# Two-layer transformer backbone: pooling mixer, grouped attention, convolved gated feed-forward

A Trainium2 kernel in Tile, and a series of changes to it. Each change is traced through the code, then its result is given.

The kernel keeps the token tiles and most working buffers at fixed offsets of one SBUF arena through `at`, and each bank of `psum` is a slice of one tile. Many matrix products run on the tensor engine as three products of high and low halves (`mm3`), while the vector, scalar and GpSimd engines make the operands and the vector and scalar engines evacuate the results. The attention loop runs `NTOT` = 160 iterations and calls the function that `extra` holds for an iteration, which builds layer 1's modulation units 3 to 5. In those units `ada_op` multiplies a weight row on GpSimd (a unit's first row straight into `accs[4]`), `ada_add` adds the other rows into `accs[4]`, and the functions of `ada_reduce` sum over partitions, transpose into `mod` and, for unit 5, store a row in `row_d`. The framework orders accesses to the same bytes in the order in which the code issues them, so the iteration numbers in `extra` decide what each buffer holds.

## The inputs

The reference program's inputs, by name, type and shape:

~~~text
x: float32 [1, 1024, 1024]
c: float32 [1, 1024]
ctx: float32 [1, 256, 1024]
c_ctx: float32 [1024]
ada_w: float32 [2, 1024, 6144]
ada_b: float32 [2, 6144]
norm_w: float32 [2, 2, 1024]
pool_w: float32 [1, 4, 256, 256]
pool_b: float32 [1, 1024]
pool_scale: float32 [1, 1024]
attn_w_qkv: float32 [1, 1024, 1536]
attn_q_gain: float32 [1, 128]
attn_k_gain: float32 [1, 128]
attn_w_o: float32 [1, 1024, 1024]
ret_w_in: float32 [0, 1024, 6144]
ret_decay_logit: float32 [0, 2, 4]
ret_gn_w: float32 [0, 2048]
ret_w_out: float32 [0, 2048, 1024]
ffn_w_up: float32 [2, 1024, 5632]
ffn_conv_w: float32 [2, 3, 5632]
ffn_conv_b: float32 [2, 5632]
ffn_w_down: float32 [2, 2816, 1024]
~~~

## The kernel

This version passes the check below. Parts that the changes do not touch are left out, as marked.

~~~python
from contextlib import ExitStack
import numpy as np
import concourse.bass as bass
import concourse.tile as tile
from concourse import mybir
from concourse.masks import make_identity
from concourse._compat import with_exitstack
F32 = mybir.dt.float32
F32R = mybir.dt.float32r
AF = mybir.ActivationFunctionType
ALU = mybir.AluOpType
AX = mybir.AxisListType
PSUM = bass.MemoryType.PSUM
DRAM = bass.MemoryType.DRAM
P = 128
D = 1024
KT = D // P
LAT = 1024
CTX = 256
TOK = LAT + CTX
NT = TOK // P
NLT = LAT // P
DFF = 2816
NJ = DFF // P
HEADS = 8
KVH = 2
HD = 128
EPS = 1e-6
GRID_W = 64
ROPE_THETA = 10000.0
WINDOWS = (2, 4, 8, 16)
SEGS = ((0, LAT), (LAT, CTX))
HEAP = 216
TM = 176
BAND = sum(P + w - 1 for w in WINDOWS)
BOFF = [sum(P + v - 1 for v in WINDOWS[:g]) for g in range(4)]
EOFF = [sum(v // 2 for v in WINDOWS[:g]) for g in range(4)]
EOFF += [sum(v // 2 for v in WINDOWS) + sum(v // 2 - 1 for v in WINDOWS[:g]) for g in range(4)]
EDGE = sum(v - 1 for v in WINDOWS)
# ... lines 40 to 53 left out
        def block(q, count):
            inside = (p >= q - h) & (p < q + h)
            return inside * (np.float32(1) / count.astype(np.float32)) - (p == q).astype(np.float32)
# ... lines 57 to 64 left out
def backbone(ctx: ExitStack, tc: tile.TileContext, io, out: bass.AP):
# ... lines 66 to 69 left out
    dram = ctx.enter_context(tc.tile_pool(name="dram", bufs=1, space=DRAM))
    x1_d = dram.tile([TOK, D], F32, name="x1_d")
    x2_d = dram.tile([LAT, D], F32, name="x2_d")
    g0_d = dram.tile([NJ, P, TOK], F32, name="g0_d")
    row_d = dram.tile([4, D], F32, name="row_d")
    nc.alloc_sbuf_tensor("arena", [P, HEAP * 256], F32)
    arena0 = nc.sbuf_base - HEAP * 1024
    cp = ctx.enter_context(tc.tile_pool(name="const", bufs=1))
    pp = ctx.enter_context(tc.tile_pool(name="psum", bufs=1, space=PSUM))
    ident = cp.tile([P, P], F32, name="ident")
    ones = cp.tile([P, 2, 32], F32, name="ones")
    c_t = cp.tile([P, KT, 32], F32, name="c_t")
    cols = cp.tile([P, 160], F32, name="cols")
    conv = [cp.tile([P, 4, 2 * NJ], F32, name=f"conv{l}") for l in range(2)]
    gain = cp.tile([P, 2, HD], F32, name="gain")
    mod = cp.tile([P, 2, 6, 2, KT], F32, name="mod")
    eps = cp.tile([P, 1], F32, name="eps")
    mixa = cp.tile([P, 2, KT], F32, name="mixa")
    mixb = cp.tile([P, 2, KT], F32, name="mixb")
    st = cp.tile([P, 4, 16], F32, name="st")
    hs = cp.tile([P, 4, 4, 8], F32, name="hs")
    stt = cp.tile([P, 8, 4], F32, name="stt")
    placed = {}
    psum = pp.tile([P, 8 * 512], F32, name="psum")
    def at(kb, *shape, r=False):
        n, o = int(np.prod(shape)), int(round(kb * 1024))
        key = o, n, r
        if key not in placed:
            placed[key] = nc.alloc_sbuf_tensor_at(
                f"a{o}_{n}{'r' if r else ''}", [P, n], F32R if r else F32, offset=arena0 + o).ap()
        v = placed[key]
        if len(shape) == 2:
            v = v.rearrange("p (a b) -> p a b", b=shape[1])
        elif len(shape) == 3:
            v = v.rearrange("p (a b c) -> p a b c", b=shape[1], c=shape[2])
        return v
    class Ring:
        def __init__(self, items):
            self.items, self.n = list(items), 0
        def __call__(self):
            self.n += 1
            return self.items[(self.n - 1) % len(self.items)]
    def bank(b):
        return psum[:, b * 512 : (b + 1) * 512]
    tm_lat, tm_ctx = at(TM, NLT, D), at(TM + 4 * NLT, NT - NLT, D)
    def tm(i, *cut):
        v = tm_lat[:, i] if i < NLT else tm_ctx[:, i - NLT]
        return v[:, cut[0] : cut[1]] if cut else v
    def tm_pair(i):
        return tm_lat[:, i : i + 2] if i < NLT else tm_ctx
# ... lines 120 to 125 left out
    def split(hi, lo, src, lo_eng=None):
        nc.scalar.copy(hi, src)
        (lo_eng or nc.gpsimd).tensor_tensor(out=lo, in0=src, in1=hi.bitcast(F32), op=ALU.subtract)
    def mm3(ps, lh, ll, rh, rl, first, last, shared=False):
        nc.tensor.matmul(ps, lh, rh, start=first, stop=False, skip_group_check=shared)
        nc.tensor.matmul(ps, lh, rl, start=False, stop=False, skip_group_check=shared)
        nc.tensor.matmul(ps, ll, rh, start=False, stop=last, skip_group_check=shared)
    def rstd_a(ss, n_mean, r):
        nc.scalar.activation(r, ss, AF.Sqrt, scale=1.0 / n_mean, bias=eps)
# ... lines 135 to 140 left out
    def rstd_from(ss, n_mean, m, r, t):
        rstd_a(ss, n_mean, r)
        rstd_b(ss, n_mean, m, r, t)
    todo = []
    def on(t, *fns):
        for fn in fns:
            todo.append((t, len(todo), fn))
# ... lines 148 to 187 left out
    tenant = {}
    def queue(key, kb, fn):
        loads.append((tenant.get(kb), fn))
        tenant[kb] = key
    def pump(key=None):
        used.add(key)
        while loads and loads[0][0] in used:
            loads.pop(0)[1]()
    def queue_ada(n, kb):
        def fn():
            u, k = units0[n // KT], n % KT
            loaded[n] = at(kb, D)
            nc.sync.dma_start(loaded[n], ada_w[0, k * P : (k + 1) * P, u * D : (u + 1) * D])
        queue(n, kb, fn)
    def pw_in():
        for g in range(4):
            nc.sync.dma_start(pwr[:, g], io["pool_w"][0, g].rearrange("(k p) c -> p k c", p=P))
# ... lines 205 to 208 left out
    def rows_in(src, a, b):
        pt, n = one(), b - a
        nc.tensor.transpose(pt[:, 0:n], src[0:n], ident[0:n, 0:n])
        nc.vector.tensor_copy(cols[:, a:b], pt[:, 0:n])
    def silu_c():
        nc.scalar.activation(c_t[:, :, 0], cols[:, 0:8], AF.Silu)
        nc.scalar.activation(c_t[:, :, 1], cols[:, 8:16], AF.Silu)
    def rows_in2():
# ... lines 217 to 219 left out
        for l in range(2):
# ... lines 221 to 223 left out
            nc.vector.tensor_copy(conv[l], pt[:, 0:176].rearrange("p (t k) -> p t k", t=4))
    def to_row(src, n, r, ps, stg):
        nc.tensor.transpose(ps[0 : n * KT, 0:P], src, ident)
        nc.vector.tensor_copy(stg[0 : n * KT], ps[0 : n * KT, 0:P])
        nc.sync.dma_start(row_d[r : r + n].rearrange("s (k p) -> (s k) p", p=P), stg[0 : n * KT])
    def row_in(dst, r):
        nc.sync.dma_start(dst, row_d[r : r + 1].partition_broadcast(P).rearrange("p a b -> p (a b)"))
    def ada_mm(n):
# ... lines 232 to 236 left out
        pump(n)
    def turned_rows(row, pt):
        for b in range(2):
            nc.tensor.transpose(pt[:, b * P : (b + 1) * P], row[:, b * P : (b + 1) * P], ident)
        return pt[:, 0:256].rearrange("p (b j r) -> p b j r", b=2, j=4)
    def ada_row(row=None):
        row = arow0() if row is None else row
        nc.vector.tensor_copy(row, bank(7)[:, 0:256])
        arows.append(row)
    arows = []
    def ada_turn(u, pt):
        ptv = turned_rows(arows.pop(), pt)
        bias = adab[0][:, u * 8 : u * 8 + 8].rearrange("p (j b) -> p b j", b=2)
        for s in range(2):
            nc.vector.tensor_tensor(
                out=mod[:, 0, u, s].rearrange("p (j b) -> p b j", b=2), in0=ptv[:, :, :, s], in1=bias, op=ALU.add)
    def scale_cols(l, sub, streams):
        for s in range(streams):
            m = mod[:, l, 3 * sub + 1, s]
            nc.vector.scalar_tensor_tensor(
                out=m, in0=m, scalar=1.0, in1=normw[:, l, sub], op0=ALU.add, op1=ALU.mult)
# ... lines 258 to 264 left out
    def rstd_of(a, b):
        rstd_from(ss[:, a:b], D, mm_[:, a:b], rs[:, a:b], tt_[:, a:b])
    def make_bands():
        o = 0
        for v in (1, 2):
            eng = nc.vector if v == 1 else nc.gpsimd
            eng.tensor_copy(bands[v], bands[0])
            for g, w in enumerate(WINDOWS):
                n = w // 2 if v == 1 else w // 2 - 1
                q = BOFF[g] + (w // 2 - 1 if v == 1 else P)
# ... lines 275 to 277 left out
    def scale_band(i):
        v = 1 if i in (0, NLT) else 2 if i in (NLT - 1, NT - 1) else 0
        nc.vector.tensor_scalar(out=scaled[i], in0=bands[v], scalar1=rs[:, i : i + 1], scalar2=1.0,
                                op0=ALU.mult, op1=ALU.mult)
    def window(kt, o, n):
# ... lines 283 to 288 left out
        for i in tiles:
            first = i * P - w // 2 + 1
            a, b = max(first, o), min(i * P + P + w // 2, o + n)
            if a < b:
                parts.append((i, a, b, BOFF[g] - first))
        ps = one()
        for q, (i, a, b, sh) in enumerate(parts):
            nc.tensor.matmul(ps[:, a - o : b - o], tm(i, kt * P, (kt + 1) * P), scaled[i][:, a + sh : b + sh],
                             start=q == 0, stop=q == len(parts) - 1, skip_group_check=True)
        hi, lo = (d[:, o : o + n] for d in dts[kt])
        split(hi, lo, ps[:, 0:n], nc.vector)
    def fold_scale(s, kt):
        g, b = divmod(kt, 2)
        hi, lo, a = pwl[s][0][:, g, b], pwl[s][1][:, g, b], mod[:, 0, 1, s, kt : kt + 1]
        nc.scalar.activation(hi, pwr[:, g, b], AF.Copy, scale=a)
        nc.vector.scalar_tensor_tensor(out=lo, in0=pwr[:, g, b], scalar=a, in1=hi.bitcast(F32),
                                       op0=ALU.mult, op1=ALU.subtract)
    pairs = Ring(psum[:, q * D : (q + 1) * D] for q in range(2))
    def mix_cols():
        for s in range(2):
            nc.vector.tensor_tensor(out=mixa[:, s], in0=mod[:, 0, 2, s], in1=poolscale, op=ALU.mult)
    def spread(dst, col):
        y = ys()
# ... lines 312 to 326 left out
    def mix_out(i, eng):
        y = ys()
        nc.vector.tensor_tensor(out=y, in0=mixps.pop(i), in1=mixrow[int(i >= NLT)], op=ALU.mult)
        eng.tensor_tensor(out=tm(i), in0=tm(i), in1=y, op=ALU.add)
    zs = at(152, KT, 32)
    def shift_a():
        nc.gpsimd.memset(zs, 0.0)
        for s in range(2):
            sh = mod[:, 0, 0, s]
            for g, w in enumerate(WINDOWS):
                k2 = slice(2 * g, 2 * g + 2)
                nc.vector.tensor_scalar(out=zs[:, k2, s], in0=sh[:, k2], scalar1=float(w), scalar2=1.0 / w,
# ... lines 339 to 352 left out
    def add_bias(i, eng):
        eng.tensor_tensor(out=tm(i), in0=tm(i), in1=brow[int(i >= NLT)], op=ALU.add)
    def square2(i):
        square(i, xh2[i], True)
    def keep(i):
        nc.sync.dma_start(x1_d[i * P : (i + 1) * P], tm(i))
# ... lines 359 to 363 left out
    def arrive(n):
        return 20.9 + 1.46 * n + 3 * (n > KT) - 0.4 * max(0, n - 15)
    raw_kb = (160, 164, 168, 172)
    tenant.update({kb: "windows" for kb in (112, 116)})
    slots = 2 * (raw_kb + (96, 100, 104, 108)) + 2 * (raw_kb + (104, 108, 112, 116)) + 2 * raw_kb
    for n in range(5 * KT):
# ... lines 370 to 389 left out
    for n in range(5 * KT):
        on(arrive(n), lambda n=n: ada_mm(n))
    for q, u in enumerate(units0[:5]):
        t = arrive(KT * q + 7) + 0.1
        on(t, ada_row)
# ... lines 395 to 408 left out
    on(arrive(31) + 1.5, lambda: scale_cols(0, 1, 2))
    for n, i in enumerate((0, 1, 8, 9, 2, 3, 4, 5, 6, 7)):
        t = 48 + 3.5 * n
        on(t, lambda i=i: mix(i))
        t = max(t + 3, 53 + 2.4 * n)
        on(t, lambda i=i: mix_out(i, nc.gpsimd))
    for n, i in enumerate((8, 9, 0, 1, 2, 3, 4, 5, 6, 7)):
        t = max(54.5 + 3.5 * n, 70 + 1.2 * n)
        on(t, lambda i=i: add_bias(i, nc.vector), lambda i=i: keep(i))
# ... lines 418 to 429 left out
    def hl(kb, *shape):
        n = int(np.prod(shape)) / 256
        return at(kb, *shape, r=True), at(kb + n, *shape, r=True)
    def play(pe, acts):
        acts = sorted(acts, key=lambda a: a[0])
        t = n = 0
        for dur, fn in pe:
            while n < len(acts) and acts[n][0] <= t + 1e-6:
                acts[n][1]()
                n += 1
            fn()
            t += dur
        for _, fn in acts[n:]:
            fn()
    def span(pe):
        return sum(d for d, _ in pe)
    HK = KT // 2
# ... lines 447 to 454 left out
    def half_of(o, q):
        return tuple(h[:, q * HK : (q + 1) * HK] for h in h2[o])
    x0 = {1: half_of(0, 0), 2: half_of(0, 1), 3: half_of(512, 1), 5: t_sp[0], 6: t_sp[1], 7: t_sp[2], 4: t_sp[3]}
    slots = [(at(o, HK, P, r=True), at(o + 2, HK, P, r=True)) for o in (152, 156, 208, 212, 80, 84, 88, 92, 120, 124, 112, 116)]
    PLAIN = ("a11", "a12", "a21", "a22")
    OPS = ("a11", "s2", "a12", "s1", "s3", "s4", "a21", "a22")
    place = {(j, op): slots[4 * j + n] for j in range(2) for n, op in enumerate(PLAIN)}
    place.update({(j, op): slots[(8 * (j - 1) + n) % 12] for j in range(2, NJ) for n, op in enumerate(OPS)})
    sfa, sfb = at(128, HK, P), at(130, HK, P)
    s1c0, vsum0, rsum0 = [at(52, 512), at(132, 512)], at(48, 512), at(50, 512)
# ... lines 465 to 475 left out
        def tt(o, x, y, f):
            nc.gpsimd.tensor_tensor(out=o, in0=x, in1=y, op=f)
# ... lines 478 to 486 left out
    STEP = {1: "a11", 2: "a12", 3: "s4", 4: "a22", 5: "s1", 6: "s2", 7: "s3", "Ga": "a11", "Gb": "a12", "Va": "a21", "Vb": "a22"}
    def banks0(j):
        g = 2 * (j % 2)
        return {1: g, 2: g, 6: 6, 5: 6, 3: g + 1, 7: 4, 4: 4}
    def ctx_ps(j, value):
        if j > 1:
            return bank(7)[:, CTX * value : CTX * value + CTX]
        return bank(((6, 2), (4, 5))[j][value])[:, 0:CTX]
# ... lines 495 to 503 left out
        def mm(k):
            mm3(ps, wh[:, k], wl[:, k], xhi[:, k], xlo[:, k], first and not k, last_ and k == HK - 1, True)
# ... lines 506 to 508 left out
        def mm(k):
            wh, wl = place[j, PLAIN[2 * half + k // HK]]
            mm3(ps, wh[:, k % HK], wl[:, k % HK], h2[o][0][:, k], h2[o][1][:, k], not k, k == KT - 1)
        return [(T3, lambda k=k: mm(k)) for k in range(KT)]
    def plus(out_, ps, other):
        nc.vector.tensor_tensor(out=out_, in0=ps, in1=other, op=ALU.add)
    def conv_ops(l, j, half, dst, src, n):
        cv, f = conv[l], half * NJ + j
        def ident():
            nc.scalar.activation(dst, src, AF.Identity, scale=cv[:, 1, f : f + 1], bias=cv[:, 3, f : f + 1])
# ... lines 519 to 525 left out
    def timed(t, gaps, fns):
        return [(t + g, fn) for g, fn in zip(gaps, fns)]
    def gated(j, c0, c1, a):
        n = c0.shape[1]
        nc.vector.tensor_tensor(out=c1, in0=c0, in1=c1, op=ALU.mult)
        nc.sync.dma_start(g0_d[j][:, a : a + n], c1)
    def ctx_acts(j, tg, tv):
        r = timed(tg, (0.1, 0.6, 1.0, 1.5), conv_ops(0, j, 0, csc[0], ctx_ps(j, 0), CTX))
        r += timed(tv, (0.1, 0.6, 1.0), conv_ops(0, j, 1, csc[1], ctx_ps(j, 1), CTX))
        return r + [(tv + 1.6, lambda: gated(j, *csc, LAT))]
# ... lines 536 to 541 left out
    def up0_acts(j, end):
# ... lines 543 to 545 left out
        t21 = max(end[j, 4] + 0.05, t12 + 2.85)
        tg = max(t21 + 4.1, end.get((j + 1, 6), 0) + 0.1)
        sums = [
            (end[j, 1] - 0.06, lambda: nc.scalar.copy(s1c0[j % 2], b0)),
            (end[j, 6], lambda: plus(vsum0, bx, s1c0[j % 2])),
# ... lines 551 to 554 left out
        ]
        return sums + lat_acts(j, t12, t21, tg) + ctx_acts(j, end[j, "Gb"], end[j, "Vb"])
    def queue_up(j):
        for p in range(2):
            def fn(p=p):
                wr0[j, p] = at(raw_kb[2 * (j % 2) + p], KT, P)
                c = p * DFF + j * P
                nc.sync.dma_start(wr0[j, p], w_up0[:, :, c : c + P])
            queue((j, p), raw_kb[2 * (j % 2) + p], fn)
    queue_up(0)
    for n in range(5 * KT, 6 * KT):
# ... lines 566 to 575 left out
    on(84, lambda: made(0, ("a21", "a22"), (1,)))
    for _, _, fn in sorted(todo, key=lambda e: e[:2]):
        fn()
    def turn_h2(o, kt, pt):
        n = 512 if o < LAT else CTX
# ... lines 581 to 583 left out
        s = 0 if o < LAT else 1
        sc, sh = mod[:, 0, 4, s, kt : kt + 1], mod[:, 0, 3, s, kt : kt + 1]
        hi, lo = (h[:, kt] for h in h2[o])
        f = feat0[o][:, kt] if o < LAT else hfr()
# ... lines 588 to 594 left out
    def ada_last(k):
        ada_mm(5 * KT + k)
        if k == KT - 1:
            ada_row(at(144, 256))
# ... lines 599 to 603 left out
    def t0_hi(m):
        nc.scalar.copy(t_sp[m][0], t_f32[m])
    def t0_lo(m):
        nc.vector.tensor_tensor(out=t_sp[m][1], in0=t_f32[m], in1=t_sp[m][0].bitcast(F32), op=ALU.subtract)
# ... lines 608 to 610 left out
    ada5 = [(0.5, lambda k=k: ada_last(k)) for k in range(KT)]
    ada5_rows = [(0.2, lambda: ada_turn(5, bank(7)[:, 256:512])), (0.1, lambda: to_row(mod[:, 0, 5], 2, 0, bank(7), at(145, P)))]
    pe, end, use = turns[:3], {}, {}
    rest = turns[3:]
    def put(items, j=None, p=None, every=0, also=()):
        also = list(also)
        t0 = span(pe)
        for n, item in enumerate(items):
            pe.append(item)
            if every and rest and n % every == every - 1:
                pe.append(rest.pop(0))
            if also:
                pe.append(also.pop(0))
        t1 = span(pe) + 0.05
        if p is not None:
            end[j, p] = t1
            if j:
                op = STEP[p]
                use[j, op] = min(t0, use.get((j, op), (t0,))[0]), t1
    for p in ("Ga", "Va", "Gb", "Vb"):
        put(step0(0, p), 0, p, every=2)
# ... lines 632 to 655 left out
    acts += [(t_lat + 0.01 * q, lambda q=q: t0_subs(q)) for q in range(HK)]
    acts += [(t_lat + 2 + n, lambda m=m: t0_hi(m)) for n, m in enumerate((1, 0, 2, 3))]
    acts += [(t_lat + 6 + n, lambda m=m: t0_lo(m)) for n, m in enumerate((1, 0, 2, 3))]
    for j, t in ((0, end0), (1, end1)):
        acts += ctx_acts(j, end[j, "Gb"], end[j, "Vb"]) + lat_acts(j, t - 0.7 + 1.3 * j, t - 0.7, t + 4 + 1.2 * j)
    acts += [(t_raw + 0.1 * n, lambda op=op: w0_make(1, op)) for n, op in enumerate(PLAIN)]
    t_made = 0
    for j in range(2, NJ):
        if j < last:
            acts.append((max(t_made, use[j, "a11"][0] - 9) + 0.01, lambda j=j: w0_load(j + 1)))
        for n, op in enumerate(OPS):
            old = [e for e in use if place[e] is place[j, op] and e[0] < j]
            t = max([use[e][1] for e in old] + [use[j, op][0] - 9, t_made + 0.02, end0 + (5 if n > 1 else 0) if j == 2 else 0])
            t_made = t
            acts.append((t, lambda j=j, op=op: w0_make(j, op)))
        made_at = {**(made_at if j > 2 else {}), j: t_made}
    for j in range(2, NJ):
# ... lines 673 to 682 left out
    def d0_wload(n):
        if n < len(seq0):
            dw_raw[n] = raw()
            nc.sync.dma_start(dw_raw[n], io["ffn_w_down"][0, seq0[n][1] * P : (seq0[n][1] + 1) * P])
# ... lines 687 to 705 left out
    def d0_next(n):
        d0_split(n)
        d0_wload(n + 4)
        d0_gload(n + 4)
# ... lines 710 to 714 left out
            c = half * 512
            mm3(bank(BANKS0[i][half]), gh[:, a * P : (a + 1) * P], gl[:, a * P : (a + 1) * P], wh[:, c : c + 512],
                wl[:, c : c + 512], f == 0, f == last)
        return [(T3, lambda half=half: mm(half)) for half in range(2)]
    xin0 = {}
    def x0_get(i):
        xin0[i] = x0_in()
        nc.sync.dma_start(xin0[i], x1_d[i * P : (i + 1) * P])
    def d0_out(i, half):
        c = half * 512
        v = tm(i, c, c + 512)
        nc.vector.tensor_tensor(out=v, in0=bank(BANKS0[i][half]), in1=g2rows[int(i >= NLT)][:, c : c + 512], op=ALU.mult)
        nc.vector.tensor_tensor(out=v, in0=v, in1=xin0[i][:, c : c + 512], op=ALU.add)
    rows = {2: 2, 5: 3}
    accs = [at(32 + 4 * s, D) for s in range(4)] + [at(92, D)]
    arow = [[at(o + 4 * q, D) for q in range(2)] for o in (48, 84)]
    ada_list = [(u, k) for u in range(6) for k in range(KT)]
    ADA0 = 3 * KT
    small = Ring((None,))
    def acc_of(u, s):
        return accs[2 * u + s if u < 2 else 0 if u == 2 else 4]
    def ada_row1(n):
        return arow[n >= ADA0][n % 2]
    def ada_load(n):
        u, k = ada_list[n]
        nc.sync.dma_start(ada_row1(n), ada_w[1, k * P : (k + 1) * P, u * D : (u + 1) * D])
    def ada_op(n):
        u, k = ada_list[n]
        streams = 2 if u < 2 else 1
        def op(s):
            acc, cc, wt = acc_of(u, s), c_t[:, k, s : s + 1], ada_row1(n)
            if n < ADA0 and k == 0:
                nc.vector.tensor_scalar(out=acc, in0=wt, scalar1=cc, scalar2=None, op0=ALU.mult)
            elif n < ADA0:
                nc.vector.scalar_tensor_tensor(out=acc, in0=wt, scalar=cc, in1=acc, op0=ALU.mult, op1=ALU.add)
            else:
                nc.gpsimd.tensor_scalar(out=wt if k else acc, in0=wt, scalar1=cc, scalar2=1.0, op0=ALU.mult, op1=ALU.mult)
            if n >= ADA0 and k:
                return
            if s == streams - 1 and n + 2 not in (ADA0, ADA0 + 1, len(ada_list), len(ada_list) + 1):
                ada_load(n + 2)
        return [lambda s=s: op(s) for s in range(streams)]
    def ada_reduce(u):
        streams = 2 if u < 2 else 1
        av = [acc_of(u, s) for s in range(streams)]
        row = av[0][:, 0:256] if u < 3 else at(136, 256)
        bias = adab[1][:, u * 8 : u * 8 + 8].rearrange("p (j b) -> p b j", b=2)
        def add_up():
            ps = small()[:, 0:256]
            for s, acc in enumerate(av):
                for j in range(4):
                    nc.tensor.matmul(
                        ps[32 * j : 32 * j + 32], ones[:, s], acc[:, j * 256 : (j + 1) * 256],
                        start=s == 0, stop=s == streams - 1, tile_position=(0, 32 * j))
            nc.vector.tensor_copy(row, ps)
        def turn():
            ptv = turned_rows(row, small())
            for s in range(streams):
                nc.vector.tensor_tensor(out=mod[:, 1, u, s].rearrange("p (j b) -> p b j", b=2), in0=ptv[:, :, :, s],
                                        in1=bias, op=ALU.add)
            if u in (1, 4):
                scale_cols(1, u // 3, streams)
        r = [add_up, turn]
        if u in rows:
            r.append(lambda: to_row(mod[:, 1, u, 0], 1, rows[u], small(), av[0][:, 256 : 256 + P] if u < 3 else at(147, P)))
        return r
    NQKV = (HEADS + 2 * KVH) * HD
    w_qkv = io["attn_w_qkv"][0].rearrange("(k p) f -> p k f", p=P)
    wq = {2: hl(0, KT, 512), 0: hl(32, KT, 512), 1: (at(80, KT, 512, r=True), at(64, KT, 512, r=True))}
    h1s = [hl(148, KT, P), hl(96, KT, P)]
    xh_, xf_ = at(104, D), at(108, D)
    kth, ktl = hl(112, KVH, TOK)
    NH = HEADS + KVH
    qks = [at(132 + 5 * q, NH, HD) for q in (2, 0)]
    qtmp, qtmp7 = at(137, NH, HD), at(40, NH, HD)
    vlat, vc = at(TM + 32, NLT, KVH * HD), at(156, NT - NLT, KVH * HD)
    css = [at(158 + 0.5 * q, 2, 64) for q in range(2)]
    wraws = {}
    wq_raw = Ring(at(o, D) for o in (96, 100, 148, 152))
    def wq_load(cg, q):
        wt = (wq_raw if cg == 2 else raw)().rearrange("p (k f) -> p k f", k=2)
        nc.sync.dma_start(wt, w_qkv[:, 2 * q : 2 * q + 2, cg * 512 : (cg + 1) * 512])
        wraws[cg, q] = wt
    def wq_split(cg, q, eng=None):
        hi, lo = (w[:, 2 * q : 2 * q + 2] for w in wq[cg])
        split(hi, lo, wraws.pop((cg, q)), eng)
    def stream(i):
        return int(i >= NLT)
    def norm_a(i, xh):
        nc.scalar.activation(xh, tm(i), AF.Square, accum_out=st[:, 0, i : i + 1])
        rstd_a(st[:, 0, i : i + 1], D, st[:, 2, i : i + 1])
    def norm_b(i, xh):
        rstd_b(st[:, 0, i : i + 1], D, *(st[:, q, i : i + 1] for q in range(1, 4)))
        nc.scalar.activation(xh, tm(i), AF.Copy, scale=st[:, 2, i : i + 1])
    def turn_half(i, l, sub, hf, xh, f, pt, on_act=False):
        s = stream(i)
        for q in range(4):
            nc.tensor.transpose(pt[:, q * P : (q + 1) * P], xh[:, (4 * hf + q) * P : (4 * hf + q + 1) * P], ident)
        for q in range(4):
            kt = 4 * hf + q
            o, sc, sh = (f[:, kt * P : (kt + 1) * P], mod[:, l, 3 * sub + 1, s, kt : kt + 1],
                         mod[:, l, 3 * sub, s, kt : kt + 1])
            if on_act:
                nc.scalar.activation(o, pt[:, q * P : (q + 1) * P], AF.Identity, scale=sc, bias=sh)
            else:
                nc.vector.tensor_scalar(out=o, in0=pt[:, q * P : (q + 1) * P], scalar1=sc, scalar2=sh,
                                        op0=ALU.mult, op1=ALU.add)
    def turn_tile(i, l, sub, xh, f, hi, lo, banks, on_act=False):
        for hf in range(2):
            turn_half(i, l, sub, hf, xh, f, banks(), on_act)
        split(hi, lo, f.rearrange("p (k t) -> p k t", k=KT))
    def prep_a(i):
        if i < NLT:
            nc.sync.dma_start(x2_d[i * P : (i + 1) * P], tm(i))
        norm_a(i, xh_)
    def rope_in(i):
        nc.sync.dma_start(css[i % 2].rearrange("p a b -> p (a b)"), io["rope"][i * P : (i + 1) * P])
    def prep_s(i):
        norm_b(i, xh_)
    def prep_b(i, hf, pt, on_act=False):
        turn_half(i, 1, 0, hf, xh_, xf_, pt, on_act)
        if hf:
            split(*h1s[i % 2], xf_.rearrange("p (k t) -> p k t", k=KT), None if i else nc.vector)
    def prep_items(i, banks, on_act=False):
        return [(0.45, lambda hf=hf: prep_b(i, hf, banks(), on_act)) for hf in range(2)]
    mmb = Ring(bank(b) for b in (4, 0, 1, 2, 3))
    def project(i, cg, bank_=None):
# ... lines 842 to 845 left out
        def mm(k):
            if not k:
                ps.append(mmb() if bank_ is None else bank_)
            mm3(ps[0], hh[:, k], hlo[:, k], wh[:, k], wl[:, k], k == 0, k == KT - 1)
        def evac():
# ... lines 851 to 891 left out
        def sines():
            eng.tensor_tensor(out=tv[:, 0], in0=x1b, in1=sinv, op=ALU.mult)
            dve.tensor_tensor(out=tv[:, 1], in0=x2b, in1=sinv, op=ALU.mult)
        def step(x, y, op):
            return lambda: dve.tensor_tensor(out=x, in0=x, in1=y, op=op)
        return [sines, step(x2b, cosv, ALU.mult), step(x1b, cosv, ALU.mult),
                step(x1b, tv[:, 1], ALU.subtract), step(x2b, tv[:, 0], ALU.add)]
    def turn_q(i, banks, halves=(0, 1)):
        for hf in halves:
            pt = banks()
            for q in range(4):
                nc.tensor.transpose(pt[:, q * P : (q + 1) * P], qks[i % 2][:, 4 * hf + q], ident)
            nc.scalar.copy(tm(i, hf * 512, (hf + 1) * 512), pt)
# ... lines 905 to 911 left out
    def shape_acts(i, which, *times):
        return [(t, lambda p=p: shape_qk(i, which, p)) for p, t in enumerate(times[: 3 if i < NLT else 2])]
    base = span(pe)
    acts += [(made_at[last - 1] + 0.01 + 0.01 * n, lambda n=n: d0_wload(n)) for n in range(2)]
# ... lines 916 to 923 left out
    outs0 = [i for tiles in GROUPS0 for i in tiles]
    acts += [(base + 60 + n, lambda i=i: x0_get(i)) for n, i in enumerate(outs0[:2])]
    ada_ops = {u: [op for n, e in enumerate(ada_list) if e[0] == u for op in ada_op(n)] for u in range(6)}
    starts = {}
    def out_acts(i, t):
        n = outs0.index(i)
        r = [(t + 0.05 + 0.01 * half, lambda half=half: d0_out(i, half)) for half in range(2)]
        return r + ([(t + 0.08, lambda: x0_get(outs0[n + 2]))] if n + 2 < NT else [])
    t23 = Ring((bank(2), bank(3)))
    tp = Ring(bank(b) for b in (5, 6, 7))
    for g, tiles in enumerate(GROUPS0):
        m, n0 = len(tiles), g * NJ
        end_f = NJ - (4 if g == 2 else 2)
        starts[g] = span(pe)
        for f in range(end_f):
            n = n0 + f
            acts.append((span(pe) + 2.7 * (n == 1), lambda n=n: d0_next(n + 2)))
            if g == 2 and f == end_f - 1:
                acts.append((span(pe) + 0.01, lambda n=n: d0_next(n + 3)))
            if n == 0:
                continue
# ... lines 945 to 947 left out
        if g == 2:
            tail = span(pe)
            acts.append((tail, lambda: d0_next(n0 + NJ - 1)))
            pe += prep_items(8, t23)
            p82, p92 = project(8, 2, bank(2)), project(9, 2, bank(3))
            between = [p82 + prep_items(9, t23), p92 + prep_items(0, t23), []]
        else:
            for f in range(end_f, NJ):
                acts.append((span(pe) + 1.4 * (f - end_f), lambda n=n0 + f: d0_next(n + 2)))
        for a, i in enumerate(tiles):
            for f in range(end_f, NJ):
                pe += d0_items(n0 + f, a)
# ... lines 960 to 962 left out
    ta, tb, tc_ = starts[0], starts[1], starts[2]
    small.n = 0
    acts += [(ta + 8 + 4.5 * n, op) for n, op in enumerate(op for u in range(3) for op in ada_ops[u])]
    acts += [(tb + 3, lambda: setattr(small, "items", [bank(4), bank(5)]))]
    acts += [(tc_ + 3, lambda: setattr(small, "items", [bank(2), bank(3)]))]
    for u, t in enumerate((tb + 12, tb + 60, tc_ + 10)):
        acts += [(t + 9 * n, fn) for n, fn in enumerate(ada_reduce(u))]
    acts += [(tc_ + 5 + 0.1 * q, lambda q=q: wq_load(2, q)) for q in range(4)]
    acts += [(tc_ + 18 + 10 * q, lambda q=q: wq_split(2, q)) for q in range(4)]
# ... lines 972 to 998 left out
    NHG = HEADS // KVH
    NU = NLT * KVH
# ... lines 1001 to 1008 left out
    def q_split(u):
        i, kv = divmod(u, KVH)
        qh, ql = qsp1 if u == 1 else qsp[u % 2]
        split(qh, ql, tm(i, kv * 512, (kv + 1) * 512).rearrange("p (h t) -> p h t", h=NHG))
# ... lines 1013 to 1025 left out
    def soft_exp(u, h):
        pb, s_ = probs[(4 * u + h) % len(probs)], stt[:, 4 * (u % 2) + h]
        nc.scalar.activation(pb, pb, AF.Exp, scale=-1.0, bias=s_[:, 0:1], accum_out=s_[:, 1:2])
# ... lines 1029 to 1048 left out
    def wo_load(k):
        wos[k] = woraw()
        nc.sync.dma_start(wos[k], io["attn_w_o"][0, k * P : (k + 1) * P])
    def wo_split(k):
        split(woh[:, k], wol[:, k], wos.pop(k))
    def v_split(a, b, src):
        split(vh[:, a:b], vl[:, a:b], src, nc.vector)
    LOOK = 3
    TS, TT = 2.5 * T3, 0.44
    i7 = NLT - 1
    p70, p71 = project(i7, 0), project(i7, 1, bank(7))
    pe += project(i7, 2) + [(0.9, lambda: turn_q(i7 - 2, ptb))] + p70 + p71[:7] + [(0.2, lambda: turn_k(i7, ptb()))] + p71[7:]
    ahead = [(0, h) for h in range(NHG)] + [(1, 0), (1, 1)]
    for n, e in enumerate(ahead):
        t = span(pe) + TS
        pe += [(TS, lambda e=e: score(*e))]
        acts += [(t - 0.1, lambda e=e: soft_max(*e))]
        if n < 5:
            acts += [(t, lambda e=e: soft_exp(*e)), (t + 2.4, lambda e=e: soft_div(*e))]
    acts += shape_acts(i7, "k", base + 5.3, base + 6.5, base + 7)
    acts += [(base + 6, lambda: q_split(0)), (base + 11.5, lambda: q_split(1)), (base + 7.5, lambda: v_split(0, NLT, vlat)),
             (base + 14.1, lambda: v_split(NLT, NT, vc)), (base + 16.7, lambda: shape_qk(i7, "q", 0))]
    pe += [(TT, lambda n=n: turn_p(n)) for n in range(LOOK)]
    play(pe, acts)
    osp = [hl(96, KT, P), hl(140, KT, P)]
    grow, g2r, xr = at(104, D), at(128, D), at(148, D)
    def out_split(i):
        split(*osp[i % 2], tm(i).rearrange("p (h t) -> p h t", h=KT))
    def xr_load(i):
        nc.sync.dma_start(xr, x2_d[i * P : (i + 1) * P])
    def out_begin():
        row_in(grow, 2)
        out_split(0)
        xr_load(0)
        nc.scalar.activation(st[:, 3, 0:1], eps, AF.Sqrt)
    heads = {7: 1, 0: 2, 2: 3, 5: 0}
    NTOT = NU * NT
    small.items = ptb.items
    for q in range(2):
        ada_load(ADA0 + q)
    def ada_add(n):
        nc.gpsimd.tensor_tensor(out=accs[4], in0=accs[4], in1=ada_row1(n), op=ALU.add)
        if n + 2 < len(ada_list):
            ada_load(n + 2)
    extra = {}
    slots = [n for n in range(NT, NTOT) if n % NT in (4, 8)]
    for n, t in zip(range(ADA0, len(ada_list)), slots):
        u, k = ada_list[n]
        extra[t] = ada_ops[u][k]
        if k:
            extra[t + 1] = lambda n=n: ada_add(n)
        if k == KT - 1:
            extra.update({t + 3 + 5 * m: fn for m, fn in enumerate(ada_reduce(u))})
    wo_at = {2: 0, 4: 1, 6: 2, 8: 3, 10: 4, 13: 5, 14: 6, 15: 7}
    pend = [ahead[5]]
    side = {n: lambda i=i, hf=hf: turn_q(i, ptb, (hf,)) for n, i, hf in ((1, i7 - 1, 0), (3, i7 - 1, 1), (16, i7, 0), (19, i7, 1))}
    side[NTOT - NT] = out_begin
    side.update(zip((4, 6, 7, 9, 11, 13), [lambda: shape_qk(i7, "q", 1)] + rope_ops(i7, "q")))
    for n in range(NTOT):
        u, k = divmod(n, NT)
        if n + LOOK < NTOT:
            turn_p(n + LOOK)
        new = []
        if k in heads:
            h = heads[k]
            us = u + (2 if h < 2 else 1)
            if us < NU:
                score(us, h)
                new.append((us, h))
        pv(n)
        for e in pend:
            soft_exp(*e)
        divs, pend = pend, []
        for e in new:
            soft_max(*e)
        for e in divs:
            soft_div(*e)
        pend = new
        if k == 0 and u + 2 < NU:
            q_split(u + 2)
        if n in side:
            side[n]()
        if n in extra:
            extra[n]()
        if u in wo_at and k == 1:
            wo_load(wo_at[u])
        if u in wo_at and k == 6:
            wo_split(wo_at[u])
    h3 = {0: (at(112, KT, 512, r=True), at(0, KT, 512, r=True)), 512: (at(16, KT, 512, r=True), at(152, KT, 512, r=True))}
    xh_ = at(132, D)
    mmb = Ring(bank(b) for b in (0, 1, 2, 3))
    tp = Ring(bank(b) for b in (4, 5, 6, 7))
    def out_half(i, half):
        oh, ol = osp[i % 2]
        ps = mmb()
        c = half * 512
        for k in range(KT):
            mm3(ps, oh[:, k], ol[:, k], woh[:, k, c : c + 512], wol[:, k, c : c + 512], k == 0, k == KT - 1)
        v = tm(i, c, c + 512)
        nc.vector.tensor_tensor(out=v, in0=ps, in1=grow[:, c : c + 512], op=ALU.mult)
        nc.vector.tensor_tensor(out=v, in0=v, in1=xr[:, c : c + 512], op=ALU.add)
    late_lo = []
    def turn3(i):
        f = tm(i)
        for hf in range(2):
            turn_half(i, 1, 1, hf, xh_, f, tp())
        hi, lo = (h[:, :, (i % 4) * P : (i % 4 + 1) * P] for h in h3[i // 4 * 512])
        if i == NLT - 2:
            late_lo.append(lambda: nc.vector.tensor_tensor(
                out=lo, in0=f.rearrange("p (k t) -> p k t", k=KT), in1=hi.bitcast(F32), op=ALU.subtract))
            nc.scalar.copy(hi, f.rearrange("p (k t) -> p k t", k=KT))
        else:
            split(hi, lo, f.rearrange("p (k t) -> p k t", k=KT), nc.vector if i == NLT - 1 else None)
    HK = KT // 2
    g_d = dram.tile([NJ, P, LAT], F32, name="g_d")
    w_up1 = io["ffn_w_up"][1].rearrange("(k p) f -> p k f", p=P)
    raws = Ring(at(o, D) for o in (168, 172, 208, 212))
    sf_early, sf_late = ([at(o, HK, P) for o in q] for q in ((172, 174, 144, 146), (128, 130, 108, 110)))
    gate_w = [hl(16, KT, P), hl(152, KT, P)]
    gate_early = [tuple(at(o, KT, P, r=True) for o in q) for q in ((108, 128), (136, 168))]
    value_early = hl(96, KT, P)
    sum_w = [[hl(o, HK, P) for o in (96, 100, 104, 136, 196)], [hl(o, HK, P) for o in (200, 148, 132, 180, 176)]]
    s1c = [at(140, 512), at(142, 512)]
    vsum, rsum = at(144, 512), at(146, 512)
    cs1 = (at(188, LAT), at(192, LAT))
    tfs = [at(40 + 16 * m, HK, 512) for m in range(4)]
    tsp = [(at(32 + 16 * m, HK, 512, r=True), at(40 + 16 * m, HK, 512, r=True)) for m in range(4)]
    feat = tm_lat.rearrange("p i (k t) -> p i k t", k=KT)
    xs = {1: tuple(h[:, :HK] for h in h3[0]), 2: tuple(h[:, HK:] for h in h3[0]), 3: tuple(h[:, HK:] for h in h3[512]),
# ... lines 1178 to 1184 left out
    def sf_of(j):
        return sf_early if j == 1 else sf_late
    gate_third = at(136, KT, P, r=True), at(104, KT, P, r=True)
    sum_third = [hl(o, HK, P) for o in (96, 100, 16, 20, 196)]
    def gate_of(j):
        return gate_early[j] if j < 2 else gate_third if j == 2 else gate_w[j % 2]
    def sums_of(j):
        return sum_third if j == 2 else sum_w[j % 2]
# ... lines 1193 to 1196 left out
        def op(o, x, y, f):
            return lambda: nc.gpsimd.tensor_tensor(out=sf[o], in0=x, in1=y, op=f)
# ... lines 1199 to 1205 left out
    def banks_of(j):
        g = 2 * (j % 2)
        return {1: g, 2: g, 6: 6, 5: 6, 3: g + 1, 7: 4, 4: 4}
# ... lines 1209 to 1214 left out
        def mm(k):
            mm3(ps, wh[:, k], wl[:, k], xhi[:, k], xlo[:, k], first and not k, k == HK - 1, True)
# ... lines 1217 to 1222 left out
    def plus(out_, ps, other):
        nc.vector.tensor_tensor(out=out_, in0=ps, in1=other, op=ALU.add)
    def up_acts(j, end):
# ... lines 1226 to 1253 left out
        t21 = max(end[j, 4] + 0.05, t12 + 2.85)
        tg = max(t21 + 4.1, end.get((j + 1, 6), 0) + 0.1 if j > 1 else 0)
        return [
            (end[j, 1], lambda: nc.scalar.copy(s1c[j % 2], b0)),
# ... lines 1258 to 1271 left out
    def t_hi(m, part):
        q = slice(0, 384) if part == 0 else slice(384, 512)
        nc.scalar.copy(tsp[m][0][:, :, q], tfs[m][:, :, q])
    def t_lo(m, eng):
        eng.tensor_tensor(out=tsp[m][1], in0=tfs[m], in1=tsp[m][0].bitcast(F32), op=ALU.subtract)
    w_load(0)
    w_load(1)
    for i in range(NLT):
# ... lines 1280 to 1294 left out
        if i == NLT - 2:
            split(*value_early, wraw[0, 1])
            for fn in w_sums(1)[:2]:
                fn()
    for fn in w_sums(1)[2:]:
        fn()
    order = [(1, 6), (1, 3), (1, 5), (1, 7), (2, 1), (1, 4)] + [(2, p) for p in (2, 6, 5, 7, 3, 4)]
    order += [(j, p) for j in range(3, NJ) for p in (1, 6, 2, 5, 7, 3, 4)]
# ... lines 1303 to 1318 left out
    acts += [(9 + 0.1 * m, lambda m=m: t_op(m, 1, nc.vector)) for m in range(4)]
    acts += [(14 + 0.1 * n, lambda m=m, q=q: t_hi(m, q)) for n, (m, q) in enumerate(((1, 0), (0, 0), (1, 1), (0, 1)))]
    acts += [(18.5, lambda: t_lo(1, nc.vector)), (18.6, lambda: t_lo(0, nc.vector))]
    acts += [(18.7, lambda: w_split(1, 3)), (18.8, lambda: w_split(1, 0)), (18.9, lambda: w_load(2)), (20, lambda: w_split(1, 4)), (20.1, lambda: w_split(2, 5))]
    acts += [(19 + 0.1 * n, lambda m=m, q=q: t_hi(m, q)) for n, (m, q) in enumerate(((2, 0), (2, 1), (3, 0), (3, 1)))]
    acts += [(end[0, "gate"] + 3, lambda: t_lo(2, nc.vector)), (end[0, "value"] + 3, lambda: t_lo(3, nc.vector))]
    for j in range(NJ):
        acts += up_acts(j, end)
    for j in range(2, NJ):
        t = end[j - 2, 4]
        for q in range(4):
            acts.append((t + (5.05 + 0.6 * (q - 2) if j == 2 and q > 1 else 0.3 + 0.01 * q), lambda j=j, q=q: w_sums(j)[q]()))
        for q, which in enumerate((5, 1, 0, 2, 3, 4)):
            if j > 2 or q:
                acts.append((t + 4.4 + 0.6 * q, lambda j=j, which=which: w_split(j, which)))
        if j + 1 < NJ:
            acts.append((t + 0.1, lambda j=j: w_load(j + 1)))
    GROUPS = ((0, 1, 2), (3, 4, 5), (6, 7))
    BANKS = {0: (0, 1), 1: (6, 7), 2: (2, 3), 3: (4, 5), 4: (0, 1), 5: (6, 7), 6: (2, 3), 7: (4, 5)}
# ... lines 1338 to 1366 left out
    def x_get(i):
        xin[i], outs[i] = x_in3(), stage()
        nc.sync.dma_start(xin[i], x2_d[i * P : (i + 1) * P])
# ... lines 1370 to 1382 left out
    AHEAD = 3
    for g, tiles in enumerate(GROUPS):
        m = len(tiles)
        tail = 2 if g < len(GROUPS) - 1 else 4
        for f in range(NJ - tail):
            n = g * NJ + f
            acts.append((t, lambda n=n: (dn_split(n + AHEAD), dn_load(n + AHEAD + 4))))
            todo_ = [(n, a) for a in range(m)]
            if n < 2:
                todo_ = [(n, 0), (n, 1)] + [(q, 2) for q in range(2) if n == 1]
            for q, a in todo_:
                for half in range(2):
                    pe.append((T3, lambda q=q, a=a, half=half: dn_mm(q, a, half)))
            t = span(pe)
            if f == 4:
                acts += [(t, lambda i=i: x_get(i)) for i in tiles]
        for n in range(g * NJ + NJ - tail, g * NJ + NJ):
            acts.append((t + 1.36 * (n % NJ - NJ + tail), lambda n=n: (dn_split(n + AHEAD), dn_load(n + AHEAD + 4))))
        for a, i in enumerate(tiles):
            for half in range(2):
                for n in range(g * NJ + NJ - tail, g * NJ + NJ):
                    pe.append((T3, lambda n=n, a=a, half=half: dn_mm(n, a, half)))
                t = span(pe)
                acts.append((t + 0.05, lambda i=i, half=half: dn_out(i, half)))
    play(pe, acts)
def ada_b_rows(io, l):
    return io["ada_b"][l].rearrange("(k p) -> k p", p=P)
_INS = ["x", "c", "ctx", "c_ctx", "ada_w", "ada_b", "norm_w", "pool_w", "pool_b", "pool_scale",
        "attn_w_qkv", "attn_q_gain", "attn_k_gain", "attn_w_o",
        "ffn_w_up", "ffn_conv_w", "ffn_conv_b", "ffn_w_down"]
def kernel(**inputs):
# ... lines 1414 to 1420 left out
    for name, a in given.items():
        arrays[f"in_{name}_dram"] = a
        io[name] = nc.dram_tensor(f"in_{name}_dram", a.shape, mybir.dt.from_np(a.dtype), kind="ExternalInput").ap()
    out = nc.dram_tensor("out_0_dram", (1, LAT, D), F32, kind="ExternalOutput").ap()
# ... lines 1425 to 1429 left out
~~~

## The check

Each version is built for the chip and then run in the instruction-level simulator with its race detector on. The run must end, and the outputs must be finite and agree with the reference within bounds. A version can fail by a data race (a PSUM bank conflict among them), a semaphore race, a deadlock, NaN or inf, wrong values, a read of memory that it has not written, or a refusal by the build. The simulator fills memory that was never written with NaN and refuses most reads of bytes that still belong to an earlier tile. Tile gives a tile its slot at its first write; tiles of one tag take their slots in the order in which the code first writes them, while other ready work may be reordered; a deadlock over slots is found when the kernel is built.

## Change 1, to the kernel above

~~~diff
--- before.py
+++ after.py
@@ -1098,7 +1098,7 @@
         if k:
             extra[t + 1] = lambda n=n: ada_add(n)
         if k == KT - 1:
-            extra.update({t + 3 + 5 * m: fn for m, fn in enumerate(ada_reduce(u))})
+            extra.update({t + 2 + 4 * m: fn for m, fn in enumerate(ada_reduce(u))})
     wo_at = {2: 0, 4: 1, 6: 2, 8: 3, 10: 4, 13: 5, 14: 6, 15: 7}
     pend = [ahead[5]]
     side = {n: lambda i=i, hf=hf: turn_q(i, ptb, (hf,)) for n, i, hf in ((1, i7 - 1, 0), (3, i7 - 1, 1), (16, i7, 0), (19, i7, 1))}
~~~

The change moves the functions returned by `ada_reduce(u)` in `extra` from `t + 3 + 5 * m` to `t + 2 + 4 * m`. Two things are to be checked: whether `add_up` reads `accs[4]` only after the last `ada_add` of its unit, and whether every function entered in `extra` keeps a key that no other entry assigns.

The slots are the iterations from 10 to 159 whose remainder by 10 is 4 or 8. Units 3, 4 and 5 take 14 to 48, 54 to 88 and 94 to 128, eight slots each. Unit 3's last `ada_add` has key 49, its `add_up` has key 50, and the next writer of `accs[4]` is `ada_ops[4][0]` at 54. Unit 4 has 89, 90 and 94 in the same roles, and unit 5 has 129 and 130. The sums are complete when they are read.

Unit 3's `turn` gets key 48 + 2 + 4 = 54. The next pass of the building loop executes `extra[t] = ada_ops[u][k]` with `t` = 54 and replaces it. Unit 4's `turn`, with its `scale_cols`, loses key 94 to `ada_ops[5][0]`.

`turn`, with the `scale_cols` that it calls, is the only printed writer of layer 1's part of `mod`, so `mod[:, 1, 3, 0]` and `mod[:, 1, 4, 0]` stay unwritten. In `turn3`, `turn_half(i, 1, 1, hf, xh_, f, tp())` takes `scalar1` from unit 4 and `scalar2` from unit 3. Its first `tensor_scalar` reads both missing parts of `mod`.

Verdict: it reads memory that it has not written, or goes out of bounds.

Result: the version read memory that it had not written, or went out of bounds.

~~~text
RuntimeError: Attempt to read data for sbuf tensor mod_74 (id: 14) accessed memory that's uninitialized
~~~

## Change 2, to the kernel above

~~~diff
--- before.py
+++ after.py
@@ -776,7 +776,7 @@
                 scale_cols(1, u // 3, streams)
         r = [add_up, turn]
         if u in rows:
-            r.append(lambda: to_row(mod[:, 1, u, 0], 1, rows[u], small(), av[0][:, 256 : 256 + P] if u < 3 else at(147, P)))
+            r.append(lambda: to_row(mod[:, 1, u, 0], 1, rows[u], small(), av[0][:, 256 : 256 + P]))
         return r
     NQKV = (HEADS + 2 * KVH) * HD
     w_qkv = io["attn_w_qkv"][0].rearrange("(k p) f -> p k f", p=P)
@@ -1094,11 +1094,12 @@
     slots = [n for n in range(NT, NTOT) if n % NT in (4, 8)]
     for n, t in zip(range(ADA0, len(ada_list)), slots):
         u, k = ada_list[n]
-        extra[t] = ada_ops[u][k]
+        extra.setdefault(t, []).append(ada_ops[u][k])
         if k:
-            extra[t + 1] = lambda n=n: ada_add(n)
-        if k == KT - 1:
-            extra.update({t + 3 + 5 * m: fn for m, fn in enumerate(ada_reduce(u))})
+            extra.setdefault(t + 1, []).append(lambda n=n: ada_add(n))
+        sums = ada_reduce(u) if k == KT - 1 else ()
+        for m, fn in enumerate(sums):
+            extra.setdefault(t + 5 + 5 * m, []).append(fn)
     wo_at = {2: 0, 4: 1, 6: 2, 8: 3, 10: 4, 13: 5, 14: 6, 15: 7}
     pend = [ahead[5]]
     side = {n: lambda i=i, hf=hf: turn_q(i, ptb, (hf,)) for n, i, hf in ((1, i7 - 1, 0), (3, i7 - 1, 1), (16, i7, 0), (19, i7, 1))}
@@ -1128,8 +1129,8 @@
             q_split(u + 2)
         if n in side:
             side[n]()
-        if n in extra:
-            extra[n]()
+        for fn in extra.get(n, ()):
+            fn()
         if u in wo_at and k == 1:
             wo_load(wo_at[u])
         if u in wo_at and k == 6:
~~~

The change makes each `extra` entry a list, moves the `ada_reduce(u)` functions to `t + 5 + 5 * m`, and stages `to_row` in `av[0]` for every unit. Two things are to be checked: whether `add_up` reads `accs[4]` before the next unit's first `ada_op` overwrites it, and whether columns 256 to 383 of `accs[4]` are free when `to_row` writes them.

Unit 3 ends at slot 48, so its last `ada_add` is at 49, its `add_up` at 48 + 5 = 53, and unit 4's first `ada_op` at 54. Unit 4 has 89, 93 and 94. Unit 5 has 129 and 133 with no unit after it. Each `add_up` therefore issues its reads of complete sums before any later GpSimd overwrite, which waits for them.

The `turn` calls of units 3 and 4 fall at 58 and 98, where `ada_ops[4][1]` and `ada_ops[5][1]` also stand. `setdefault` with `append` keeps both, `turn` first. `row` for these units is `at(136, 256)`, outside `accs[4]` at 92 to 96 KiB, so the writes at 54 and 94 leave it whole. The second `ada_op` of a unit writes its weight row, at 84 or 88 KiB.

Among the units from 3 up only 5 is in `rows`, so this staging is used once, at 143. `add_up` read columns 256 to 383 at 133, and no entry of `ada_list` follows to accumulate there. The bytes are free for the eight staged partitions and hold them for the DMA to `row_d`.

Verdict: it passes the check.

Result: the version passed the check.

## Change 3, on top of change 2

~~~diff
--- before.py
+++ after.py
@@ -776,7 +776,7 @@
                 scale_cols(1, u // 3, streams)
         r = [add_up, turn]
         if u in rows:
-            r.append(lambda: to_row(mod[:, 1, u, 0], 1, rows[u], small(), av[0][:, 256 : 256 + P]))
+            r.append(lambda: to_row(mod[:, 1, u, 0], 1, rows[u], small(), av[0][:, 256 : 256 + P] if u < 3 else at(147, P)))
         return r
     NQKV = (HEADS + 2 * KVH) * HD
     w_qkv = io["attn_w_qkv"][0].rearrange("(k p) f -> p k f", p=P)
~~~

The change returns the `to_row` staging of units from 3 upward to `at(147, P)`, leaving earlier units in `av[0]`. Two things are to be checked: whether the bytes of `at(147, P)` hold nothing live from `qks` or `osp` when `to_row` uses them, and whether row 3 of `row_d` is written from that staging before it is read.

`at(147, P)` spans 147 to 147.5 KiB. `qks[0]` starts at 142 KiB and holds 10 × 128 floats, 5 KiB, so it ends exactly at 147; `qks[1]` covers 132 to 137. `osp[1]` is `hl(140, KT, P)`, 140 to 148 KiB, and does contain the staging. The loop's only `out_split` is the one in `out_begin`, at iteration 150, with `i` = 0, and it writes `osp[0]` at 96 to 104 KiB. Unit 5's `to_row` runs at 128 + 5 + 10 = 143, when `osp[1]` has no contents. A later write there waits for the staging's DMA to finish reading.

`rows[5]` is 3, and `turn` of unit 5 writes `mod[:, 1, 5, 0]` at 138. At 143 `to_row` transposes that slice, copies eight partitions to the staging, and stores them in `row_d[3:4]`; the copy and the store share the staging, so they keep that order. The `row_in` at 150 reads row 2. No iteration up to 143 reads row 3, and a later read of it depends on this store through the `row_d` tile.

Verdict: it passes the check.

Result: the version passed the check.

## Change 4, on top of change 3

~~~diff
--- before.py
+++ after.py
@@ -757,7 +757,7 @@
     def ada_reduce(u):
         streams = 2 if u < 2 else 1
         av = [acc_of(u, s) for s in range(streams)]
-        row = av[0][:, 0:256] if u < 3 else at(136, 256)
+        row = av[0][:, 0:256]
         bias = adab[1][:, u * 8 : u * 8 + 8].rearrange("p (j b) -> p b j", b=2)
         def add_up():
             ps = small()[:, 0:256]
~~~

The change places `row` in the first 256 columns of `av[0]` for every unit, where units from 3 upward used `at(136, 256)`. Two things are to be checked: whether the matmuls in `add_up` have read `acc` before `row` is written over it, and whether `row` still holds the sums from `add_up` when `turn` reads it.

`add_up` first issues its four matmuls, which read columns 0 to 1023 of `acc` and write the four 32-partition slices of `ps`. `nc.vector.tensor_copy(row, ps)` reads all of `ps`, so it depends on every one of them. The matmul over columns 0 to 255 has read its operand before the copy puts `row` over it, and the sums are right at that moment.

For unit 3, `add_up` runs at 48 + 5 = 53 and `turn` at 58. `row` is now `accs[4][:, 0:256]`. At 54 `ada_ops[4][0]` has `k` = 0, so `out=wt if k else acc` writes `weight row * c` over all 1024 columns of `accs[4]`. The framework keeps this order, so there is no race. At 58 `turn` transposes unit 4's first product instead of unit 3's sums.

Unit 4 loses its sums likewise between 93 and 98, at 94. Unit 5 has no successor and survives. `mod[:, 1, 3, 0]` and `mod[:, 1, 4, 0]` get finite but wrong values, and `turn3` applies them as the shift and scale of every latent tile, so the output is wrong.

Verdict: it gives wrong values.

Result: the version gave wrong values.

~~~text
output 0 (1, 1024, 1024): relative error 7.622e-02 (under 2e-2 is asked for); farthest at (0, 818, 460): -0.5768383145332336 for -2.0130295753479004
~~~
